# A change to a kernel

A Trainium2 kernel in raw Bass. Each change is traced through the code before it is run; then its result is given, and at the end why.

## The inputs

From the reference program:

~~~python
D_MODEL = 2048
BATCH = 1
SEQ = 256
DEPTH = 1
EPS = 1e-6
BLOCK = 128
NEG_INF = -1e30
MLA_HEADS = 8
MLA_NOPE = 128
MLA_ROPE = 64
MLA_V = 128
MLA_Q_RANK = 512
MLA_KV_RANK = 256
MLA_QK = MLA_NOPE + MLA_ROPE
ROPE_THETA = 10000.0
SWA_HEADS = 16
SWA_KV_HEADS = 2
SWA_HD = 64
SWA_GROUP = SWA_HEADS // SWA_KV_HEADS
WINDOW = 128
N_BUCKETS = 32
MAX_DISTANCE = 128
PEER_HEADS = 8
PEER_NKEYS = 128
PEER_N = PEER_NKEYS * PEER_NKEYS
PEER_DQ = 256
PEER_TOPK = 16
PEER_CHUNK = 64
MLA_OUT = MLA_HEADS * MLA_V
SWA_OUT = SWA_HEADS * SWA_HD
MIX_WIDTH = MLA_OUT + SWA_OUT
IN_SPLITS = (MLA_Q_RANK, MLA_KV_RANK, MLA_ROPE, SWA_HEADS * SWA_HD, SWA_KV_HEADS * SWA_HD, SWA_KV_HEADS * SWA_HD)
IN_COLS = sum(IN_SPLITS)
GRID_W = 64
DA_HEADS = 4
DA_HEAD_DIM = 128
DA_WIDTH = DA_HEADS * 2 * DA_HEAD_DIM
Q_BLOCK = 128
NA_HEADS = 8
NA_HEAD_DIM = 128
NA_WIDTH = NA_HEADS * NA_HEAD_DIM
NA_KH_MAX = 8
NA_KW = 16
D_FF = 4 * D_MODEL
N_BRANCHES = 2
IN_COLS_2 = sum(IN_SPLITS_2)
def setup_inputs(seed=0):
    out = dict(first_inputs(seed))
    for name, value in second_inputs(seed + 1).items():
        if name != "x":
            out[name + "_2"] = value
    return out
def setup_inputs(seed=0):
    import zlib
    import numpy as np
    out = dict(_drawn_inputs(seed))
    spreads = {}
    factors = {'swa_sinks': 2.759, 'lam_k1_2': 64.0, 'na_rpb_2': 4.796, 'lam_k2_2': 3.724}
    for name, (base, spread) in spreads.items():
        noise = np.random.default_rng([zlib.crc32(name.encode()), seed]).standard_normal(out[name].shape)
        drawn = base * np.exp(spread * noise) if base else spread * noise
        out[name] = __import__('jax').numpy.asarray(drawn.astype(out[name].dtype))
    for name, factor in factors.items():
        out[name] = (out[name] * factor).astype(out[name].dtype)
    return out
~~~

## The kernel

This version passes the check below. Parts that the changes do not touch are left out, as marked.

~~~python
import numpy as np
NPIECE = 1024
def threshold_rows():
    import math
    thr = [float(b) for b in range(17)]
    for j in range(1, 16):
        thr.append(float(math.ceil(16.0 * 8.0 ** (j / 16.0) - 1e-9)))
    thr[0] = -3.0e38
    return np.array(thr, np.float32)
def constants():
    p = np.arange(128)
    c = np.zeros((128, 882), np.float32)
# ... lines 13 to 30 left out
def build(nc, D, out):
    import math
    import concourse.bass as bass
    from concourse import mybir
    from contextlib import ExitStack
# ... lines 36 to 42 stand in the diff
            return ctx.enter_context(nc.sbuf_tensor(name, shape, dt))
        sems = {}
        def sem(name):
            if name not in sems:
                sems[name] = ctx.enter_context(nc.semaphore(name))
            return sems[name]
# ... lines 49 to 51 left out
        AA = sb("AA", [128, 16, 2, 256], f32r)
        AH, AL = AA[:, :, 0, :], AA[:, :, 1, :]
        BB = sb("BB", [128, 16, 2, 256], f32r)
        BH, BL = BB[:, :, 0, :], BB[:, :, 1, :]
        R = sb("R", [128, 2, 2048])
        Y = sb("Y", [128, 2, 2048])
# ... lines 58 to 60 left out
        C = sb("C", [128, 882])
        GC = sb("GC", [128, 92])
# ... lines 63 to 66 left out
        PS = ctx.enter_context(nc.psum_tensor("PS", [128, 8, 512], f32))
        banks = [PS[:, i, :] for i in range(8)]
        ident, causal, upper, token = C[:, 0:128], C[:, 128:256], C[:, 256:384], C[:, 384:386]
# ... lines 70 to 75 left out
        def bf(ap):
            return ap.bitcast(f32)
        def row2(a, n, src):
            return src[:, a:a + n].rearrange("p (t n) -> p t n", t=2)
        def hl(buf, k0=0):
# ... lines 81 to 138 left out
        order = []
# ... lines 140 to 176 left out
        def walk(steps):
            count, latest, passed = {}, {}, {}
            def go(step, *a):
                if step in steps:
                    steps[step](*a)
            def up(engine, name):
                count[name] = count.get(name, 0) + 1
                latest[engine] = (sem(name), count[name])
                return latest[engine]
# ... lines 186 to 196 left out
            def fresh(engine, *toks):
                need = {}
                for s, v in flat(toks):
                    if v > max(passed.get((engine, s.name), 0), need.get(s.name, (s, 0))[1]):
                        need[s.name] = (s, v)
                for name, (s, v) in need.items():
                    passed[engine, name] = v
                return list(need.values())
            def everyone():
                return list(latest.values())
# ... lines 207 to 211 left out
                return ST[:, a:a + n]
            class Slots:
                def __init__(self, items, toks=()):
                    self.free = [(i, list(toks)) for i in items]
# ... lines 216 to 221 stand in the diff
                        tasks.remove(g)
                for _ in range(n_idle):
                    if idle and next(idle[0], 1) == 1:
                        idle.pop(0)
            def take(slots):
                while not slots.free:
                    step()
                return slots.free.pop(0)
            def wait_for(slots):
                while not slots.free:
                    yield
                return slots.free.pop(0)
# ... lines 234 to 252 left out
            misc = Slots([4, 5, 6, 7])
# ... lines 254 to 268 left out
            def split_held():
                while low_held:
                    go("split_lo", low_held.pop(0))
                    up("DVE", "lo_split")
            def ensure_split(i, hold=False):
                while n_split[0] <= min(i, len(order) - 1):
                    n = n_split[0]
                    while n_load[0] <= min(n + NR - 1, len(order) - 1):
                        go("load_piece", n_load[0])
                        n_load[0] += 1
                    go("split_hi", n)
                    up("ACT", "hi_split")
                    low_held.append(n)
                    if not hold:
                        split_held()
                    n_split[0] += 1
# ... lines 285 to 290 left out
            def used_up(hold=False):
                last = up("PE", "piece_used")
                if at[0] < len(order):
                    ensure_split(at[0] + NH - 2, hold)
                return last
            def gemm(name, first, kts, lh, ll, ltok, step_idle=1, hold=0, mid=False, lead=LEAD, low_late=False):
                pair, free = take(accs)
                b = [banks[2 * pair], banks[2 * pair + 1]]
                n = kts // 2
                for c in range(n):
                    while len(ltok) < (min(c + lead, n) if c >= hold else c + 1):
                        step(0)
                    i, low = piece(name, first + c, hold=low_late)
                    high = fresh("PE", (s_hi, i + 1))
                    if mid:
                        go("mm", i, b, c, n, lh, ll, high, low, fresh("PE", ltok[c], free), (0,))
                        step(step_idle)
                        split_held()
                        go("mm", i, b, c, n, lh, ll, [], [], [], (1,))
                    else:
                        go("mm", i, b, c, n, lh, ll, high, low, fresh("PE", ltok[c], free))
                    last = used_up(low_late and not mid)
                    if c < n - 1:
# ... lines 314 to 320 stand in the diff
                for c in range(n - 3):
                    while len(ltok) < min(c + LEAD, n):
                        step(0)
                    i, low = piece(name, first + c)
                    go("mm", i, b, c, n, lh, ll, fresh("PE", (s_hi, i + 1)), low, fresh("PE", ltok[c], free))
                    used_up()
                    step()
                while len(ltok) < n:
                    step(0)
                held = [(piece(name, first + c, n - 1 - c), c) for c in range(n - 3, n)]
                for t in range(2):
                    go("mm_rows", [(i, c, split if t == 0 else []) for (i, split), c in held], t, b, n, lh, ll,
                       fresh("PE", ltok, free))
                    if t == 0:
                        last = up("PE", "rows_done")
# ... lines 336 to 342 stand in the diff
            def gemm_wide(name, units, both, toks, post, lead=2):
                taken = [take(accs) for _ in units]
                for c in range(4):
                    while len(toks) < min(2 * c + lead, 8):
                        step(0)
                    for n, (u, (pair, free)) in enumerate(zip(units, taken)):
# ... lines 349 to 355 stand in the diff
                        elif n < len(units):
                            step()
            def transposed(srcs, bank, *toks):
                go("transpose", srcs, bank, fresh("PE", toks))
                return up("PE", "transposed")
            def trans_split(src, kts, hi, lo, gcol, toks, free, done, pause=True):
                for k0 in range(0, kts, 2):
                    bank, bfree = yield from wait_for(misc)
                    tk = transposed([src(k0 + i, t) for i in range(2) for t in range(2)], bank, toks, bfree)
                    if pause:
                        yield
                    g = None if gcol is None else [gcol(k0), gcol(k0 + 1)]
                    wa = fresh("ACT", tk, free)
                    th = up("ACT", "x_hi")
                    wv = fresh("DVE", th, free)
                    go("x_split", bank, hi(k0, 2), lo(k0, 2), g, wa, wv)
                    low = up("DVE", "x_lo")
                    misc.give(bank, low)
                    done.append(low)
# ... lines 375 to 379 left out
            def norm_part(ssp, F, toks):
                s, part = stat(2), stat(2)
                go("norm_part", ssp, s, part, F, fresh("DVE", toks))
                return part, up("DVE", "norm_part")
            def norm_row(ss, F, r, part, toks):
                go("norm_row", ss, F, r, part, fresh("DVE", toks))
                return up("DVE", "row_root")
            def late_stat(ssp, F, toks, delay):
                ss, r, box = stat(2), stat(2), []
                def later():
# ... lines 390 to 395 left out
            def late_squares(src, junk, F, toks, delay):
                ss, r, box = stat(2), stat(2), []
                def later():
# ... lines 399 to 432 left out
            def rope(x, U, H, c, s, toks, room=None):
                go("rope", x, U, H, c, s, TMP if room is None else room, fresh("DVE", toks, latest["DVE"]))
                return up("DVE", "roped")
            def evac2(pair, b, last, dst, *toks, r=None):
# ... lines 437 to 442 left out
            def attend(scores, U, nk, scale, sink, pslots, blocks, pv, finish, combine=None, per_head=None, added=None, slack=0):
                bank, bfree = yield from wait_for(misc)
                tk = scores(bank, bfree)
# ... lines 446 to 475 left out
                bank, bfree = yield from wait_for(misc)
                tk = transposed([ps[:, 128 * n:128 * n + 128] for n in range(blocks)], bank, te, bfree)
# ... lines 478 to 489 left out
                bank, bfree = yield from wait_for(misc)
                tk = pv(bank, PTb[:, pt, :], [tc, bfree])
# ... lines 492 to 533 left out
            nA = []
# ... lines 535 to 547 left out
            def bias_gen():
                t2, tk, t_sel = {}, {}, {}
# ... lines 550 to 578 left out
                for n in range(8):
                    looked[n], bfree = yield from wait_for(misc)
# ... lines 581 to 614 left out
            def k_side(te=te):
# ... lines 616 to 625 left out
                for k in range(2):
                    bank, bfree = yield from wait_for(misc)
                    tk = transposed([pad[:, t, k, d] for d in range(2) for t in range(2)], bank, tn, bfree)
# ... lines 629 to 638 left out
            def kpe_side(bank=bank, last=last):
# ... lines 640 to 644 left out
                bank, bfree = yield from wait_for(misc)
                go("kpe_turn", half, bank, fresh("PE", tc, bfree))
                tk = up("PE", "kpe_turned")
# ... lines 648 to 656 left out
            def q_side(ts, te, j):
# ... lines 658 to 661 left out
                for k0 in (0, 2):
                    bank, bfree = yield from wait_for(misc)
                    tk = transposed([ts[:, t, 128 * (k0 + i):128 * (k0 + i) + 128] for i in range(2) for t in range(2)],
# ... lines 665 to 679 left out
            def swa_unit(t, h0):
                U = 2 if t else 4
# ... lines 682 to 832 left out
            def mla_unit(t, h0):
                U = 2 if t else 4
# ... lines 835 to 932 left out
            def sub_scores(c):
                i, split = piece("sub_keys", c)
                for q4 in range(2):
                    for t in range(2):
# ... lines 937 to 940 left out
                        tk = used_up() if end else up("PE", "sub_scores")
# ... lines 942 to 1015 left out
            def q_post(u, pair, last):
                qi, qfree = take(q_slots)
                go("q_low", qi, pair, fresh("ACT", last, qfree))
                tl = up("ACT", "q_low")
# ... lines 1020 to 1023 left out
                th = up("ACT", "q_hi")
# ... lines 1025 to 1033 left out
            def row_of_r2(start=everything):
# ... lines 1035 to 1038 left out
                bank, bfree = yield from wait_for(misc)
                tk = transposed([half[:, 128 * t:128 * t + 128] for t in range(2)], bank, a, bfree)
# ... lines 1041 to 1049 left out
            def u_post(u, pair, last):
                ti, tfree = take(sum_slots)
                go("gelu_low", ti, pair, fresh("ACT", last, tfree, t_row))
                tl = up("ACT", "gelu_low")
# ... lines 1054 to 1056 left out
                def later():
# ... lines 1058 to 1074 left out
            def prepare(sc):
                free = vdone.get(sc - 2)
                done = wB[sc] = []
                gated, high = {}, {}
# ... lines 1079 to 1106 left out
            nA, r_ready = [], []
            for sc in range(16):
# ... lines 1109 to 1113 left out
                for j in range(4):
# ... lines 1115 to 1117 left out
                    if sc == 15:
                        t_R = t_R + out_r
# ... lines 1120 to 1125 left out
            everything = everyone()
# ... lines 1127 to 1146 left out
            def qk_post(pair, b, last, name, dst, j, turn, mul):
                ts, free = take(rows)
                te = evac2(pair, b, last, lambda t: ts[:, t, :], free, t_r3, r=r3)
                def later():
# ... lines 1151 to 1160 left out
                    for k0 in (0, 2):
                        bank, bfree = yield from wait_for(misc)
                        tk = transposed([ts[:, t, 128 * (k0 + i):128 * (k0 + i) + 128] for i in range(2) for t in range(2)],
# ... lines 1164 to 1190 left out
            def na_unit(h):
# ... lines 1192 to 1204 left out
                def masked_first():
# ... lines 1206 to 1208 left out
                    yield from attend(scores, 2, 256, 1.0, None, pslots, 4, pv, finish,
                                      added=(lambda u: nbs[h % 2][:, 256 * u:256 * u + 256].rearrange("p (s k) -> p s k", s=2),
# ... lines 1211 to 1267 left out
            nC = []
# ... lines 1269 to 1284 left out
            branch_read = last
            everything = everyone()
            go("load_post", "post_mix", fresh("POOL", everything))
            t_gw = landing("post_landed")
            n_sq = [0]
            t_sq = []
            def square(x, acc, toks, scale=1.0):
                wa = fresh("ACT", toks, latest["ACT"])
                go("junk_square", junks[n_sq[0] % 4], x, acc, scale, wa)
                n_sq[0] += 1
                return up("ACT", "junk_square")
            def weigh(j, ty, t_gw, ssy):
                c = slice(512 * j, 512 * j + 512)
                for t in range(2):
                    a = square(Y[:, t, c], ssy[:, t, j:j + 1], [ty, everything, t_r4], r4[:, t:t + 1])
                    t_sq.append(a)
                    go("scaled_gain", Y[:, t, c], Y[:, t, c], c, r4[:, t:t + 1], fresh("DVE", a, t_gw))
# ... lines 1302 to 1308 stand in the diff
                        wa = fresh("ACT", tk, branch_read)
                        th = up("ACT", "x_hi")
                        wv = fresh("DVE", th, branch_read)
# ... lines 1312 to 1318 stand in the diff
                        a.append(up("DVE", "post_add"))
                    ready.append(a)
                    turned.append([])
                    for k0 in (4 * j, 4 * j + 2):
                        bank, bfree = yield from wait_for(misc)
# ... lines 1324 to 1333 stand in the diff
                while len(turned) < 8:
                    yield
                for j in range(4):
                    for t in range(2):
                        t_R.append(square(R[:, t, 512 * j:512 * j + 512], ssr[:, t, j:j + 1], ready[j]))
                    yield
                go("norm_stat", ssr, ss4, 2048, r4, fresh("DVE", t_R))
# ... lines 1341 to 1344 left out
            ssy = stat(8).rearrange("p (t c) -> p t c", t=2)
            t_gain, row_ends, r_mix = [], [], stat(2)
            def weighed_rows(j):
                c = slice(512 * j, 512 * j + 512)
# ... lines 1349 to 1358 stand in the diff
                    pair, b, last = gemm("w_out_2", 8 * j, 16, BH, BL, nC)
                    for t in range(2):
# ... lines 1361 to 1369 stand in the diff
            up_free = everything
            t_R = []
            go("load_post", "post_mlp", fresh("POOL", everything))
            t_gw = landing("post_landed")
            z_slots = Slots(range(4), everything)
            wB, vdone = {s: [] for s in range(8)}, {}
            ss4, r4, t_r4 = stat(2), stat(2), []
            tasks.append(mlp_squares(r_ready, nA))
            def up_post(u, pair, last):
                zi, zfree = take(z_slots)
                go("up_low", zi, pair, fresh("ACT", last, zfree))
                tl = up("ACT", "up_low")
                go("up_sum", zi, pair, fresh("DVE", tl))
# ... lines 1383 to 1385 left out
                def later():
# ... lines 1387 to 1392 left out
                    th = up("ACT", "square_hi")
# ... lines 1394 to 1427 left out
            for s in range(9):
# ... lines 1429 to 1435 left out
                for j in range(4):
                    if d == 7 and j == 3:
                        part, t_part = norm_part(ssy[:, :, 0:3], 2048, t_sq[-6:])
# ... lines 1439 to 1454 left out
        def tensor_program(e):
            def mm(outp, l, r, start, stop):
                return e.matmul(outp, l, r, start=start, stop=stop)
            def consts(wpe, wact=(), wdve=()):
                for mark in wpe:
                    e.wait_ge(*mark)
            def gemm_piece(i, b, c, n, lh, ll, high, low, free, kks=(0, 1)):
# ... lines 1462 to 1477 left out
                for kk in kks:
                    kt = 2 * c + kk
                    w = slice(512 * kk, 512 * kk + 512)
                    for t in range(2):
                        a = slice(128 * t, 128 * t + 128)
                        last = mm(b[t][:, :], lh[:, kt, a], wlo[:, s, w], False, kt == 2 * n - 1)
                if kks[-1] == 1:
                    last.then_inc(s_used, 1)
            def gemm_rows(held, t, b, n, lh, ll, free):
                for mark in free:
                    e.wait_ge(*mark)
                a = slice(128 * t, 128 * t + 128)
                for i, c, split in held:
                    s = i % NH
                    for mark in split:
                        e.wait_ge(*mark)
                    for kk in range(2):
                        kt = 2 * c + kk
                        w = slice(512 * kk, 512 * kk + 512)
                        mm(b[t][:, :], lh[:, kt, a], whi[:, s, w], False, False)
                        high = mm(b[t][:, :], ll[:, kt, a], whi[:, s, w], False, False)
                        last = mm(b[t][:, :], lh[:, kt, a], wlo[:, s, w], False, kt == 2 * n - 1)
                    if t == 1:
                        high.then_inc(s_hi_used, 1)
# ... lines 1502 to 1514 stand in the diff
                        w = slice(256 * kk + 128 * m, 256 * kk + 128 * m + 128)
                        last = mm(b[m][:, :], whi[:, s, w], x, kt == 0, False)
                last.then_inc(s_hi_used, 1)
                for mark in low:
                    e.wait_ge(*mark)
                for kk in range(4):
                    kt = 4 * c + kk
                    for m in range(2):
# ... lines 1523 to 1528 stand in the diff
                for n, s in enumerate(srcs):
                    last = e.transpose(banks[bank][:, 128 * n:128 * n + 128], s, ident)
                last.then_inc(sem("transposed"), 1)
            def bias_mm(bank, slot, parts, ready):
                for mark in ready:
                    e.wait_ge(*mark)
                for k in range(8):
                    for i, part in enumerate(parts):
                        last = mm(banks[bank][:, 64 * k:64 * k + 64], OH[slot][:, k, :], part, i == 0, i == 2)
                last.then_inc(sem("bias_looked_up"), 1)
            def kpe_mm(i, bank, split, free):
# ... lines 1540 to 1544 left out
                o = banks[bank][0:64, 0:256]
                for kt in range(16):
                    w = slice(64 * kt, 64 * kt + 64)
                    mm(o, whi[:, s, w], AH[:, kt, :], kt == 0, False)
                    high = mm(o, whi[:, s, w], AL[:, kt, :], False, False)
                    last = mm(o, wlo[:, s, w], AH[:, kt, :], False, kt == 15)
                high.then_inc(s_hi_used, 1)
# ... lines 1552 to 1567 left out
            def swa_pv(bank, pt, h0, U, nk, ready):
# ... lines 1569 to 1575 left out
                last.then_inc(sem("weighed"), 1)
# ... lines 1577 to 1591 left out
            def mla_pv(bank, pt, h0, U, nk, ready):
# ... lines 1593 to 1600 left out
                last.then_inc(sem("weighed"), 1)
            def sub_scores(i, c, q4, t, bank, end, split, ready):
# ... lines 1603 to 1607 left out
                for m in range(4):
# ... lines 1609 to 1613 left out
                    high = mm(o, AL[:, hp, a], whi[:, s, w], False, False)
                    last = mm(o, AH[:, hp, a], wlo[:, s, w], False, True)
                if end:
                    high.then_inc(s_hi_used, 1)
# ... lines 1618 to 1625 left out
            def da_pv(bank, pt, h, ready):
                for mark in ready:
                    e.wait_ge(*mark)
                for kb in range(2):
                    last = mm(banks[bank][:, 0:256], pt[:, 128 * kb:128 * kb + 128],
                              VA[:, kb, 256 * h:256 * h + 256], kb == 0, kb == 1)
                last.then_inc(sem("weighed"), 1)
            def na_scores(bank, h, ready):
                for mark in ready:
                    e.wait_ge(*mark)
                for t in range(2):
                    last = mm(banks[bank][:, 256 * t:256 * t + 256], QN[:, h, 128 * t:128 * t + 128], KN[:, h, :], True, True)
                last.then_inc(sem("scores"), 1)
            def na_pv(bank, pt, h, ready):
                for mark in ready:
                    e.wait_ge(*mark)
                for t in range(2):
                    for kb in range(2):
                        last = mm(banks[bank][:, 128 * t:128 * t + 128],
# ... lines 1645 to 1651 stand in the diff
        def scalar_program(e):
            def act(o, x, func, name, **kw):
                e.activation(o, x, func, **kw).then_inc(sem(name), 1)
            def consts(wpe, wact, wdve):
                for mark in wact:
                    e.wait_ge(*mark)
            def prime(s):
                e.wait_ge(sem("prime"), 1)
                e.activation(s[:, 1:2], s[:, 0:1], ACT.Copy)
            def split_hi(n):
# ... lines 1662 to 1665 left out
                e.activation(whi[:, n % NH, :], raw[:, n % NR, :], ACT.Copy).then_inc(s_hi, 1)
            def x_square(j, ssx, landed, _):
                c = slice(512 * j, 512 * j + 512)
                for mark in landed:
                    e.wait_ge(*mark)
                act(Y[:, 0, c], R[:, 0, c], ACT.Square, "x_square_a", accum_out=ssx[:, 0, j:j + 1])
            def x_split(bank, hi, lo, g, ready, _):
                for mark in ready:
                    e.wait_ge(*mark)
                b = banks[bank][:, :].rearrange("p (k n) -> p k n", k=2)
                if g is None:
                    act(hi, b, ACT.Copy, "x_hi")
                else:
                    e.activation(hi[:, 0:1, :], b[:, 0:1, :], ACT.Copy, scale=g[0])
                    act(hi[:, 1:2, :], b[:, 1:2, :], ACT.Copy, "x_hi", scale=g[1])
            def row_squares(s0, s1, j0, j1, ss, F, r, ready, _, __):
# ... lines 1682 to 1684 left out
            def group_squares(x, t, ss, ready):
                for mark in ready:
                    e.wait_ge(*mark)
                act(TMP[:, :], x[:, t, :], ACT.Square, "group_square", accum_out=ss[:, t:t + 1])
            def head_square(tmp, x, ready):
# ... lines 1690 to 1695 stand in the diff
                act(d0, b[0][:, :], ACT.Copy, "out_a", scale=1.0 if r is None else r[:, 0:1])
            def row_exp(s, U, nk, ps, nm, sm, scale, per_head, ready):
                for mark in ready:
                    e.wait_ge(*mark)
                for u in range(U):
                    last = e.activation(ps[:, u * nk:(u + 1) * nk], s[:, u * nk:(u + 1) * nk], ACT.Exp,
                                        bias=nm[:, u:u + 1], scale=scale if per_head is None else per_head[:, u:u + 1],
                                        accum_out=sm[:, u:u + 1])
                last.then_inc(sem("row_exp"), 1)
# ... lines 1705 to 1708 left out
            def copy_pt(pt, bank, blocks, ready):
                for mark in ready:
                    e.wait_ge(*mark)
                act(PTb[:, pt, 0:128 * blocks], banks[bank][:, 0:128 * blocks], ACT.Copy, "pt_a")
# ... lines 1713 to 1754 left out
            def sub_out(c, q4, t, bank, r, ready):
# ... lines 1756 to 1758 left out
                act(SC[:, t, h0:h0 + 4, :], banks[bank][:, :].rearrange("p (h n) -> p h n", h=4), ACT.Copy, "sub_out",
                    scale=r[:, t:t + 1])
# ... lines 1761 to 1787 left out
            def cols(dst, bank, mul, ready):
                for mark in ready:
                    e.wait_ge(*mark)
                act(dst, banks[bank][:, :].rearrange("p (k n) -> p k n", k=2), ACT.Copy, "cols", scale=mul)
            def da_out(bank, h, t, ready):
                for mark in ready:
                    e.wait_ge(*mark)
                act(QA[:, 2 * h:2 * h + 2, 128 * t:128 * t + 128],
                    banks[bank][:, 0:256].rearrange("p (c n) -> p c n", c=2), ACT.Copy, "da_out")
            def gate_sigmoid(j, b, r, ready):
                for mark in ready:
                    e.wait_ge(*mark)
                e.activation(gate[j][:, 0, :], b[0][:, :], ACT.Sigmoid, scale=r[:, 0:1])
                act(gate[j][:, 1, :], b[1][:, :], ACT.Sigmoid, "gate_sigmoid", scale=r[:, 1:2])
            def junk_square(junk, x, acc, scale, ready):
                for mark in ready:
                    e.wait_ge(*mark)
                act(junk, x, ACT.Square, "junk_square", scale=scale, accum_out=acc)
            def up_low(zi, pair, ready):
                for mark in ready:
                    e.wait_ge(*mark)
                act(zs[zi].rearrange("p (m n) -> p m n", m=2), PS[:, 2 * pair:2 * pair + 2, 256:512], ACT.Copy, "up_low")
            def square_hi(zi, k, ready):
                for mark in ready:
# ... lines 1812 to 1818 stand in the diff
                  "gelu": gelu, "r2_row": r2_row, "gelu_low": gelu_low,
                  "expert_hi": expert_hi, "lam_exp": lam_exp, "cols": cols, "da_out": da_out,
                  "gate_sigmoid": gate_sigmoid,
                  "junk_square": junk_square, "up_low": up_low, "square_hi": square_hi})
        def vector_program(e):
            at, turn = [0], [0]
# ... lines 1825 to 1827 left out
            def root(ss, n, F, y, mul=1.0, plus=None):
                w = RT[:, turn[0] % 2, 0:2 * n].rearrange("p (a n) -> p a n", a=2)
                turn[0] += 1
                x, a = [w[:, i, :] for i in range(2)]
                first = mul * 9.0 / 64.0
# ... lines 1833 to 1837 left out
                then(e.tensor_scalar(y.bitcast(i32), x.bitcast(i32), -0.5,
                                     1597463007.0 - 1.0e5 + math.log2(first) * 2.0 ** 23, ALU.mult, ALU.add))
# ... lines 1840 to 1851 left out
            def consts(wpe, wact, wdve):
                for mark in wdve:
                    e.wait_ge(*mark)
            def split_lo(n):
# ... lines 1856 to 1858 left out
                e.tensor_tensor(wlo[:, n % NH, :], raw[:, n % NR, :], bf(whi[:, n % NH, :]), ALU.subtract).then_inc(s_lo, 1)
# ... lines 1860 to 1871 left out
            def norm_part(ssp, s, part, F, ready):
# ... lines 1873 to 1876 left out
                e.tensor_scalar(part, s, 1.0 / F, 1e-6, ALU.mult, ALU.add).then_inc(sem("norm_part"), 1)
            def norm_row(ss, F, r, part, ready):
                for mark in ready:
                    e.wait_ge(*mark)
                root(ss, 1, F, r, 1.0, part).then_inc(sem("row_root"), 1)
# ... lines 1882 to 1890 left out
            def x_split(bank, hi, lo, g, _, ready):
# ... lines 1892 to 1894 left out
                if g is None:
                    e.tensor_tensor(lo, b, bf(hi), ALU.subtract).then_inc(sem("x_lo"), 1)
                else:
# ... lines 1898 to 1900 left out
                    last.then_inc(sem("x_lo"), 1)
            def head_sum(tmp, U, ss, ready):
# ... lines 1903 to 1905 left out
            def head_root(ss, U, L, mul, r, ready):
                for mark in ready:
                    e.wait_ge(*mark)
                root(ss, 2 * U, L, r, mul).then_inc(sem("head_root"), 1)
            def head_scale(x, U, L, r, ready):
# ... lines 1911 to 1914 left out
            def rope(x, U, H, c, s, room, ready):
# ... lines 1916 to 1922 left out
                for i in range(2):
                    e.tensor_tensor(a[:, :, i, :], x[:, :, i, :], cb, ALU.mult)
                    last = e.tensor_tensor(b[:, :, i, :], x[:, :, 1 - i, :], sn, ALU.mult)
                then(last)
# ... lines 1927 to 1932 stand in the diff
                if r is None:
                    e.tensor_copy(d1, b[1][:, :]).then_inc(sem("out_v"), 1)
                else:
                    e.tensor_scalar(d1, b[1][:, :], r[:, 1:2], None, ALU.mult).then_inc(sem("out_v"), 1)
            def row_max(bank, U, nk, m, nm, sink, scale, per_head, ready):
                for mark in ready:
                    e.wait_ge(*mark)
                then(e.tensor_reduce(m, banks[bank][:, 0:U * nk].rearrange("p (u k) -> p u k", u=U), AX.X, ALU.max))
# ... lines 1941 to 1944 left out
                if per_head is None:
                    last = e.tensor_scalar(nm, m, -scale, None, ALU.mult)
# ... lines 1947 to 1949 left out
            def biased_max(bank, U, nk, added, ps, m, nm, sink, ready):
# ... lines 1951 to 1962 left out
            def sink_gap(es, sink, m, ready):
                for mark in ready:
                    e.wait_ge(*mark)
                e.tensor_tensor(es, sink, m, ALU.subtract).then_inc(sem("sink_gap"), 1)
# ... lines 1967 to 1973 left out
            def copy_pt(pt, bank, blocks, ready):
                for mark in ready:
                    e.wait_ge(*mark)
                e.tensor_copy(PTb[:, pt, 0:128 * blocks], banks[bank][:, 0:128 * blocks]).then_inc(sem("pt_v"), 1)
# ... lines 1978 to 2016 left out
            def angles(pf, ready):
# ... lines 2018 to 2031 left out
                for bits in (8, 19, 30, None):
                    if bits is None:
                        part = rest
                    else:
                        part = math.floor(rest * 2.0 ** (bits - 3)) / 2.0 ** (bits - 3)
# ... lines 2037 to 2121 left out
            def q_lo(u, qi, ready):
# ... lines 2123 to 2125 left out
                e.tensor_tensor(AL[:, k, :], qsum[qi].rearrange("p (m n) -> p m n", m=2), bf(AH[:, k, :]),
                                ALU.subtract).then_inc(sem("q_lo"), 1)
# ... lines 2128 to 2150 left out
            def gate_gap(hs, ready):
                for mark in ready:
                    e.wait_ge(*mark)
                e.tensor_tensor(idg[2].rearrange("p (h k) -> p h k", h=8)[:, hs], W2[:, hs],
                                W2[:, hs, 0:1].to_broadcast([128, 4, 16]), ALU.subtract).then_inc(sem("gate_gap"), 1)
# ... lines 2156 to 2228 left out
            def expert_lo(sc, k0, ready):
# ... lines 2230 to 2232 left out
                e.tensor_tensor(AL[:, o:o + 2, :], glt[sc % 2][:, 256 * k0:256 * k0 + 512].rearrange("p (k n) -> p k n", k=2),
                                bf(AH[:, o:o + 2, :]), ALU.subtract).then_inc(sem("expert_lo"), 1)
# ... lines 2235 to 2249 left out
            def da_combine(ps, ri, rl, lam, ready):
# ... lines 2251 to 2256 left out
                e.scalar_tensor_tensor(out=ps[:, 0:256], in0=ps[:, 0:256], scalar=ri[:, 0:1], in1=ps[:, 256:512],
                                       op0=ALU.mult, op1=ALU.subtract).then_inc(sem("da_combined"), 1)
# ... lines 2259 to 2303 left out
                last.then_inc(sem("gate_sum"), 1)
            def post_gain(o, x, c, ready):
                for mark in ready:
                    e.wait_ge(*mark)
                e.tensor_tensor(o, x, grow[:, c], ALU.mult).then_inc(sem("post_gain"), 1)
            def post_add(t, c, r, x, ready):
                for mark in ready:
                    e.wait_ge(*mark)
                e.scalar_tensor_tensor(out=R[:, t, c], in0=x[:, t, c], scalar=r[:, t:t + 1], in1=R[:, t, c], op0=ALU.mult,
                                       op1=ALU.add).then_inc(sem("post_add"), 1)
            def scaled_gain(o, x, c, r, ready):
                for mark in ready:
                    e.wait_ge(*mark)
                e.scalar_tensor_tensor(out=o, in0=x, scalar=r, in1=grow[:, c], op0=ALU.mult,
                                       op1=ALU.mult).then_inc(sem("post_gain"), 1)
# ... lines 2319 to 2332 left out
            def square_lo(zi, k, ready):
                for mark in ready:
                    e.wait_ge(*mark)
                e.tensor_tensor(BL[:, k:k + 2, :], zs[zi].rearrange("p (m n) -> p m n", m=2), bf(BH[:, k:k + 2, :]),
                                ALU.subtract).then_inc(sem("square_lo"), 1)
            def down_row(b, t, c, ready):
                for mark in ready:
                    e.wait_ge(*mark)
                e.tensor_tensor(Y[:, t, c], Y[:, t, c], b[t][:, :], ALU.add).then_inc(sem("down_add"), 1)
            def down_add(b, c, ready):
                for mark in ready:
                    e.wait_ge(*mark)
                for t in range(2):
# ... lines 2346 to 2352 stand in the diff
                  "k_scale": k_scale, "k_rows": k_rows, "spread_kpe": spread_kpe, "residual": residual,
                  "scaled_residual": scaled_residual, "group_root": group_root, "q_sum": q_sum, "q_lo": q_lo, "top16": top16, "i16_cast": i16_cast, "candidates": candidates,
                  "gate_gap": gate_gap, "gate_norm": gate_norm, "rank_halves": rank_halves, "rank_match": rank_match,
                  "rank_pick": rank_pick, "rank_sum": rank_sum, "expert_ids": expert_ids,
# ... lines 2357 to 2359 left out
                  "down_row": down_row, "post_gain": post_gain, "post_add": post_add, "relu_square": relu_square,
                  "scaled_gain": scaled_gain, "row_squared": row_squared, "up_sum": up_sum, "square_lo": square_lo,
                  "down_add": down_add})
        def gpsimd_program(e):
            def prime(s):
                e.memset(s, 1.0).then_inc(sem("prime"), 1)
            def load_inputs(BD):
                e.dma_start(GC[:, :], D["gain_cols"]).then_inc(sem("gain_cols_landed"), 16)
                e.dma_start(POS[:, :], D["pos"]).then_inc(sem("pos_landed"), 16)
                e.dma_start(C[:, 834:882], D["consts"][:, 834:882]).then_inc(sem("freq_landed"), 16)
# ... lines 2370 to 2375 left out
            def reload_x(ready):
                for mark in ready:
                    e.wait_ge(*mark)
                e.dma_start(R[:, :, :], x_v).then_inc(sem("x_again"), 16)
# ... lines 2380 to 2417 left out
        def sync_program(e):
            def load_inputs(_):
                e.dma_start(ident, D["consts"][:, 0:128]).then_inc(sem("ident_landed"), 16)
            def load_x(j):
                c = slice(512 * j, 512 * j + 512)
                e.dma_start(R[:, :, c], x_v[:, :, c]).then_inc(sem(f"x_landed{j}"), 16)
            def load_consts():
                e.dma_start(C[:, 128:834], D["consts"][:, 128:834]).then_inc(sem("consts_landed"), 16)
# ... lines 2426 to 2440 left out
            def store(j, t, ready):
# ... lines 2442 to 2444 left out
                e.dma_start(out_v[:, t, c], R[:, t, c]).then_inc(sem(f"out_stored{2 * j + t}"), 16)
# ... lines 2446 to 2453 left out
        def _(e):
            sync_program(nc.sync)
        @block.gpsimd
        def _(e):
            gpsimd_program(nc.gpsimd)
        @block.scalar
        def _(e):
            scalar_program(nc.scalar)
        @block.vector
        def _(e):
            vector_program(nc.vector)
        @block.tensor
        def _(e):
# ... lines 2467 to 2486 left out
    I = {k: np.asarray(v) for k, v in inputs.items()}
# ... lines 2488 to 2548 left out
~~~

## The check

Each version is built for the chip and then run in the instruction-level simulator with its race detector on. The run must end, and the outputs must be finite and agree with the reference within bounds. A version can fail by a data race, a semaphore race, a deadlock, NaN or inf, wrong values, a read of memory that it has not written, or a refusal by the build. The simulator fills memory that was never written with NaN and refuses most reads of bytes that still belong to an earlier tile.

## Change 1, to the kernel above

~~~diff
--- before.py
+++ after.py
@@ -36,7 +36,7 @@
     f32, f32r = mybir.dt.float32, mybir.dt.float32r
     i32, u32, b16 = mybir.dt.int32, mybir.dt.uint32, mybir.dt.bfloat16
     ALU, ACT, AX = mybir.AluOpType, mybir.ActivationFunctionType, mybir.AxisListType
-    LEAD, LEADT = 3, 4
+    LEAD, LEADT, WARM_JOINT = 3, 4, 7
     NR, NH, NST = 5, 3, 1112
     with ExitStack() as ctx:
         def sb(name, shape, dt=f32):
@@ -216,6 +216,10 @@
                 def give(self, item, *toks):
                     self.free.append((item, list(toks)))
             tasks, idle = [], []
+            def keep_warm(n):
+                bank, bfree = misc.free.pop(0)
+                go("warm", bank, n, fresh("PE", bfree))
+                misc.give(bank, up("PE", "warmed"))
             def step(n_idle=1):
                 for g in list(tasks):
                     if next(g, 1) == 1:
@@ -314,7 +318,7 @@
                         step(step_idle)
                     split_held()
                 return pair, b, last
-            def gemm_rows(name, first, kts, lh, ll, ltok, after):
+            def gemm_rows(name, first, kts, lh, ll, ltok, after, late_split=False):
                 pair, free = take(accs)
                 b = [banks[2 * pair], banks[2 * pair + 1]]
                 n = kts // 2
@@ -336,7 +340,7 @@
                     else:
                         for _ in held:
                             last = up("PE", "piece_used")
-                        if at[0] < len(order):
+                        if at[0] < len(order) and not late_split:
                             ensure_split(at[0])
                     after(t, b, last)
                 return pair, b, last
@@ -349,7 +353,8 @@
                         i, low = piece(name, 4 * u + c)
                         high = fresh("PE", (s_hi, i + 1))
                         b = [banks[2 * pair], banks[2 * pair + 1]]
-                        go("mm_wide", i, b, c, both, high, low, fresh("PE", toks[2 * c:2 * c + 2], free))
+                        go("mm_wide", i, b, c, both, high, low, fresh("PE", toks[2 * c], free),
+                           fresh("PE", toks[2 * c + 1]))
                         last = used_up()
                         if c == 3:
                             post(u, pair, last)
@@ -1302,7 +1307,7 @@
                     a = up("DVE", "post_gain")
                 return a
             def mix_residual(r, tr, toks, lastR, ready, done):
-                turned = []
+                turned = [None]
                 def split(j):
                     for k0, bank, tk in turned[j]:
                         g = [GC[:, 70 + k0 + i:71 + k0 + i] for i in range(2)]
@@ -1312,7 +1317,8 @@
                         go("x_split", bank, AH[:, k0:k0 + 2, :], AL[:, k0:k0 + 2, :], g, wa, wv)
                         done.append(up("DVE", "x_lo"))
                         misc.give(bank, done[-1])
-                for j in range(4):
+                ensure_split(at[0] + 1)
+                for j in range(1, 4):
                     a = []
                     for t in range(2):
                         go("post_add", t, slice(512 * j, 512 * j + 512), r, Y, fresh("DVE", tr, toks, lastR))
@@ -1324,10 +1330,7 @@
                         tk = transposed([R[:, t, 128 * (k0 + i):128 * (k0 + i) + 128] for i in range(2) for t in range(2)],
                                         bank, a, bfree)
                         turned[-1].append((k0, bank, tk))
-                    if j == 0:
-                        ensure_split(at[0] + 1)
-                    else:
-                        yield
+                    yield
                     split(j)
                     yield
             def mlp_squares(ready, turned):
@@ -1349,10 +1352,45 @@
                 def after(t, b, last):
                     go("post_gain", Y[:, t, c], b[t][:, :], c, fresh("DVE", last, t_gw, everything))
                     t_gain.append(up("DVE", "post_gain"))
-                    a = square(b[t][:, :], ssy[:, t, j:j + 1], [t_gain[-1], everything])
+                    a = square(b[t][:, :], ssy[:, t, j:j + 1], [last, everything])
                     t_sq.append(a)
                     if j == 3:
                         row_ends.append(norm_row(ssy[:, t, 3:4], 2048, r_mix[:, t:t + 1], part[:, t:t + 1], [a, t_part]))
+                return after
+            nA, r_ready, added = [], [], []
+            def first_add(t):
+                go("post_add", t, slice(0, 512), r_mix, Y, fresh("DVE", row_ends[t], t_gain, t_R))
+                added.append(up("DVE", "post_add"))
+            def first_turn(weighed):
+                def turn(t):
+                    bank, bfree = take(misc)
+                    return bank, transposed([R[:, t, 128 * k:128 * k + 128] for k in range(4)], bank, added[t], bfree)
+                def high(t, k0, bank, tk):
+                    go("half_hi", bank, t, k0, fresh("ACT", tk, branch_read))
+                    return up("ACT", "x_hi")
+                def low(t, k0, bank, th):
+                    go("half_lo", bank, t, k0, fresh("DVE", th, branch_read))
+                    return up("DVE", "x_lo")
+                def after(t, b, last):
+                    if t == 0:
+                        weighed(t, b, last)
+                        first_add(0)
+                        return
+                    bank0, tk = turn(0)
+                    weighed(t, b, last)
+                    keep_warm(WARM_JOINT)
+                    th = [high(0, k0, bank0, tk) for k0 in (0, 2)]
+                    ensure_split(at[0], True)
+                    first_add(1)
+                    bank1, tk = turn(1)
+                    for k0 in (0, 2):
+                        tl = low(0, k0, bank0, th[k0 // 2])
+                    misc.give(bank0, tl)
+                    for k0 in (0, 2):
+                        nA.append(low(1, k0, bank1, high(1, k0, bank1, tk)))
+                    misc.give(bank1, nA[-1])
+                    split_held()
+                    r_ready.append(list(added))
                 return after
             for j in range(4):
                 if j < 3:
@@ -1361,9 +1399,8 @@
                         weighed_rows(j)(t, b, last)
                 else:
                     part, t_part = norm_part(ssy[:, :, 0:3], 2048, t_sq)
-                    pair, b, last = gemm_rows("w_out_2", 8 * j, 16, BH, BL, nC, weighed_rows(j))
+                    pair, b, last = gemm_rows("w_out_2", 8 * j, 16, BH, BL, nC, first_turn(weighed_rows(j)), True)
                 accs.give(pair, t_gain[-2:], t_sq[-2:])
-            nA, r_ready = [], []
             everything = everyone()
             finish_tasks()
             tasks.append(mix_residual(r_mix, row_ends, t_gain, t_R, r_ready, nA))
@@ -1502,13 +1539,16 @@
                         last.then_inc(s_used, 1)
                 if t == 0:
                     last.then_inc(sem("rows_done"), 1)
-            def wide_piece(i, b, c, both, high, low, free):
+            def wide_piece(i, b, c, both, high, low, free, second):
                 s = i % NH
                 for mark in free:
                     e.wait_ge(*mark)
                 for mark in high:
                     e.wait_ge(*mark)
                 for kk in range(4):
+                    if kk == 2:
+                        for mark in second:
+                            e.wait_ge(*mark)
                     kt = 4 * c + kk
                     x = both[:, kt, :, :].rearrange("p a n -> p (a n)")
                     for m in range(2):
@@ -1523,6 +1563,12 @@
                         w = slice(256 * kk + 128 * m, 256 * kk + 128 * m + 128)
                         last = mm(b[m][:, 0:256], wlo[:, s, w], both[:, kt, 0, :], False, kt == 15)
                 last.then_inc(s_used, 1)
+            def warm(bank, n, ready):
+                for mark in ready:
+                    e.wait_ge(*mark)
+                for _ in range(n):
+                    last = mm(banks[bank][:, 0:256], ident, C[:, 0:256], True, True)
+                last.then_inc(sem("warmed"), 1)
             def transpose(srcs, bank, ready):
                 for mark in ready:
                     e.wait_ge(*mark)
@@ -1645,7 +1691,7 @@
                                   pt[:, 256 * t + 128 * kb:256 * t + 128 * kb + 128],
                                   VN[:, kb, 128 * h:128 * h + 128], kb == 0, kb == 1)
                 last.then_inc(sem("weighed"), 1)
-            walk({"consts": consts, "mm": gemm_piece, "mm_rows": gemm_rows, "mm_wide": wide_piece, "transpose": transpose, "bias_mm": bias_mm,
+            walk({"consts": consts, "warm": warm, "mm": gemm_piece, "mm_rows": gemm_rows, "mm_wide": wide_piece, "transpose": transpose, "bias_mm": bias_mm,
                   "kpe_mm": kpe_mm, "kpe_turn": kpe_turn, "swa_scores": swa_scores, "swa_pv": swa_pv,
                   "mla_scores": mla_scores, "mla_pv": mla_pv, "sub_scores": sub_scores,
                   "da_scores": da_scores, "da_pv": da_pv, "na_scores": na_scores, "na_pv": na_pv})
@@ -1690,6 +1736,13 @@
                 for mark in ready:
                     e.wait_ge(*mark)
                 act(tmp, x, ACT.Square, "head_square")
+            def half_hi(bank, t, k0, ready):
+                for mark in ready:
+                    e.wait_ge(*mark)
+                for k in (k0, k0 + 1):
+                    last = e.activation(AH[:, k, 128 * t:128 * t + 128], banks[bank][:, 128 * k:128 * k + 128], ACT.Copy,
+                                        scale=GC[:, 70 + k:71 + k])
+                last.then_inc(sem("x_hi"), 1)
             def evac2(b, d0, d1, r, ready, _):
                 for mark in ready:
                     e.wait_ge(*mark)
@@ -1812,7 +1865,7 @@
                     e.wait_ge(*mark)
                 act(BH[:, k:k + 2, :], zs[zi].rearrange("p (m n) -> p m n", m=2), ACT.Copy, "square_hi")
             walk({"prime": prime, "consts": consts, "split_hi": split_hi, "x_square": x_square, "x_split": x_split, "row_squares": row_squares,
-                  "group_squares": group_squares, "head_square": head_square, "evac2": evac2, "row_exp": row_exp,
+                  "group_squares": group_squares, "head_square": head_square, "half_hi": half_hi, "evac2": evac2, "row_exp": row_exp,
                   "sink_exp": sink_exp, "copy_pt_a": copy_pt, "rope_tables": rope_tables, "scaled_cols": scaled_cols,
                   "kpe_out": kpe_out, "kpe_in": kpe_in, "squares": squares,
                   "residual_square": residual_square, "q_low": q_low, "q_hi": q_hi, "sub_out": sub_out, "gate_exp": gate_exp,
@@ -1927,6 +1980,15 @@
                 e.wait_ge(s_vec, at[0])
                 e.tensor_tensor(x[:, :, 0, :], a[:, :, 0, :], b[:, :, 0, :], ALU.subtract)
                 e.tensor_tensor(x[:, :, 1, :], a[:, :, 1, :], b[:, :, 1, :], ALU.add).then_inc(sem("roped"), 1)
+            def half_lo(bank, t, k0, ready):
+                for mark in ready:
+                    e.wait_ge(*mark)
+                for k in (k0, k0 + 1):
+                    a = slice(128 * t, 128 * t + 128)
+                    last = e.scalar_tensor_tensor(out=AL[:, k, a], in0=banks[bank][:, 128 * k:128 * k + 128],
+                                                  scalar=GC[:, 70 + k:71 + k], in1=bf(AH[:, k, a]), op0=ALU.mult,
+                                                  op1=ALU.subtract)
+                last.then_inc(sem("x_lo"), 1)
             def evac2(b, d0, d1, r, _, ready):
                 for mark in ready:
                     e.wait_ge(*mark)
@@ -2346,7 +2408,7 @@
                     last = e.tensor_tensor(Y[:, t, c], Y[:, t, c], b[t][:, :], ALU.add)
                 last.then_inc(sem("down_add"), 1)
             walk({"consts": consts, "split_lo": split_lo, "x_square": x_square, "norm_stat": norm_stat, "norm_part": norm_part, "norm_row": norm_row, "row_squares": row_squares,
-                  "x_split": x_split, "head_sum": head_sum, "head_root": head_root, "head_scale": head_scale, "rope": rope, "evac2": evac2,
+                  "x_split": x_split, "head_sum": head_sum, "head_root": head_root, "head_scale": head_scale, "rope": rope, "half_lo": half_lo, "evac2": evac2,
                   "row_max": row_max, "biased_max": biased_max, "sink_gap": sink_gap, "row_inv": row_inv, "copy_pt_v": copy_pt, "above": above, "above_sel": above_sel, "table_steps": table_steps, "mask_parts": mask_parts,
                   "bias_mask": bias_mask, "angles": angles, "pad_k": pad_k, "swa_out": swa_out,
                   "mla_out": mla_out, "gain_rows": gain_rows, "gain_row": gain_row, "q_scale": q_scale,
~~~

### Trace

1. Hunks in order.
- `WARM_JOINT = 7` is a constant.
- `keep_warm` pops a misc bank (4 to 7), emits "warm" and gives the bank back with sem "warmed".
- `gemm_rows` gains `late_split`, which skips `ensure_split(at[0])`.
- `gemm_wide` splits the `toks` wait in two.
- `mix_residual` starts at j = 1 with `turned = [None]`.
- `weighed_rows.after` lets the square wait on `last` instead of `t_gain[-1]`.
- `first_add` and `first_turn` move column block 0 (R columns 0:512, AH/AL k 0..3) into the last w_out_2 GEMM.
- `wide_piece` takes `second`.
- The new `warm`, `half_hi` and `half_lo` are registered on PE, ACT and DVE.

2. Wide GEMM waits. With lead = 2 the loop holds until `len(toks) >= 2c+2`, so `toks[2*c+1]` exists at c = 0 (index 1) and at c = 3 (index 7). Piece c uses kt = 4c..4c+3. The first token covers kt 4c and 4c+1, and the second covers 4c+2 and 4c+3. `if kk == 2` places the second wait before kt 4c+2, and the low pass comes later on the same in-order PE queue. For the second unit `fresh` returns nothing for these two tokens, because the first unit already waited. This closes.

3. Does nA still carry eight entries in k order? `first_turn` appends only the t = 1 lows: low(1,0) for k 0,1 and low(1,2) for k 2,3. The t = 0 lows are issued before these on DVE with the same sem "x_lo". A wait for the later count therefore covers them. Then j = 1, 2, 3 each append two, giving 8. `while len(turned) < 8` ends. `r_ready` gets `list(added)` as entry 0, so `ready[j]` in `mlp_squares` lines up. `turned[1]` is the first appended list after `None`. This closes.

4. Could the new order deadlock?
- PE issues rows t = 0 (rows_done), rows t = 1, transposes of R row 0 (waiting on added[0]), warm, then transposes of row 1 (waiting on added[1]).
- DVE issues post_gain 0, row root 0, post_add 0, post_gain 1, row root 1, post_add 1, four half_lo, then split_lo.
- ACT issues square 0, square 1, two half_hi for t = 0, split_hi, then two half_hi for t = 1.
- added[0] needs square 0 and rows_done, both ahead of the transposes. added[1] needs square 1 and row 1, which do not need the transposes.
- split_hi needs slots freed by rows t = 1, which also come earlier on PE. The held split_lo is emitted by `split_held()` before the end.

No cycle appears in these lists.

5. `misc.free.pop(0)` has no wait if the list is empty. bank0 is taken just before, so two of the four banks must be free at that point. By then all of nC has been produced, since `while len(ltok) < n` has ended. Which tasks remain is in left-out lines, so this is only a possibility.

6. The new operands.
- half_hi reads `banks[bank][:, 128*k:128*k+128]` with k 0..3, which are columns 0:512. The transposes fill the same columns in srcs order.
- The gains `GC[:, 70+k]` match those in `split`.
- half_lo has one PSUM input plus SBUF operands, within the one-PSUM-input rule.
- warm writes 256 fp32 columns from `C[:, 0:256]`, within one bank. Columns 128:256 come from `load_consts`, whose wait on PE is in a left-out line; it lies very early in the kernel.
- AH writes wait on `branch_read`, as the replaced writes did.

post_add 0 waits on row_ends[0], t_gain and t_R, so r_mix[:, 0:1] and Y are complete before it reads them.

7. PSUM access in `after`. Two instructions read b[t]: `go("post_gain", Y[:, t, c], b[t][:, :], ...)` on DVE and `square(b[t][:, :], ...)` on ACT. Is anything left between them? Before, the square waited on `t_gain[-1]`, the semaphore of post_gain itself. Now `wa` is built from `[last, everything]` and `latest["ACT"]`.

`last` is a PE token (rows_done or piece_used). `everything` was taken before these GEMMs, and `latest["ACT"]` is an ACT token. None of them covers the current post_gain. post_gain waits on `last`, `t_gw` and `everything`, and on no square of the same bank.

8. First trip: j = 0, t = 0. The GEMM ends and `last` rises. DVE starts reading 512 columns of banks[2*pair], and ACT starts reading the same 512 columns of the same bank, both released by the same PE count. For t = 1 it is the other bank of the pair, again with both readers. j = 1 and 2 repeat this. At j = 3, t = 0, both are released by rows_done.

ACT and DVE differ only in queue backlog, so overlap is the expected case. The Trainium skill's PSUM page states that two engines on one bank and quadrant at once raise PSUM_COLLISION, reads against reads included, with ScalarE-read against VectorE-read measured on every run. It also says the hardware does not arbitrate.

9. Is there more of the same kind? For bank0, `th` is built from high(0,0) and high(0,2). low(0,0) waits only on th[0], so it could read columns 0:256 while half_hi(0,2) reads columns 256:512 of that bank. However, low(0,0) sits behind post_add 1 on DVE, so overlap there is less likely.

For bank1 the loop issues high(1,0), low(1,0), high(1,2), low(1,2). low(1,0) waits on high(1,0), while high(1,2) on ACT waits on the transposes and `branch_read` only. So high(1,2) runs beside low(1,0) on bank1. Disjoint columns do not help, since the rule goes by bank and quadrant. The replaced `x_split` made DVE wait until both ACT activations of its bank had finished.

10. Do the other PSUM readers keep apart? evac2 gives b[0] to ACT and b[1] to DVE. up_sum waits on up_low. These stay separated, and no printed line restores the order removed in step 7. The bank release `accs.give(pair, t_gain[-2:], t_sq[-2:])` covers both readers for the next PE write, so no write races with a read.

11. Weighing. The counts, indices, queue order and new operands hold. The one order lost is between ACT and DVE reads of the same PSUM bank, at every t of w_out_2 and again on bank0 and bank1 in `first_turn`. No value depends on it in a model without collisions, so a check that tracks only conflicts involving a write would let it through. Under the bank rule as stated it is a bank conflict, met first at j = 0, t = 0. The forecast is a bank conflict, with real doubt because both sides only read.

Verdict before the run: it fails with a data race (chance of passing: 45 in 100).

### Result

The version failed with a data race.

~~~text
PsumBankConflict: PSUM bank conflict (core 0): DVE READ(PS) and the earlier Activation READ(PS) both use PSUM bank 0, partitions 0-31, and nothing orders them: the earlier instruction is Activation instruction #1421 and engine DVE is only synchronized with Activation instructions through #1420.
Prior Instruction I-7921 : ACT Activation wait:S[gate_sum]>=4 out=[dt.float32@M_set+10240:[[12288, 128], [1, 512]], dt.float32@ST_set+951:[[1112, 128], [1, 1]]] in=[dt.float32@PS_set:[[4096, 128], [1, 512]], 0, 1, 0] func=ActivationFunctionType.Square  update:S[junk_square]++1
Current Instruction I-14530 : DVE TensorTensor wait:S[gate_sum]>=4 out=[dt.float32@Y_set:[[4096, 128], [1, 512]]] in=[dt.float32@PS_set:[[4096, 128], [1, 512]], dt.float32@M_set+8192:[[12288, 128], [1, 512]]] op=AluOpType.mult  update:S[post_gain]++1
~~~

## Trying a fix

Steps 7 and 8: Activation #1421 (I-7921, the square) and DVE I-14530 (`post_gain`) read bank 0 at j = 0, t = 0; DVE is synchronized only through #1420. Restoring `t_gain[-1]` orders them. Step 9's slips on bank0 and bank1 need each low after both highs.

~~~diff
--- before.py
+++ after.py
@@ -1353,5 +1353,5 @@
                     go("post_gain", Y[:, t, c], b[t][:, :], c, fresh("DVE", last, t_gw, everything))
                     t_gain.append(up("DVE", "post_gain"))
-                    a = square(b[t][:, :], ssy[:, t, j:j + 1], [last, everything])
+                    a = square(b[t][:, :], ssy[:, t, j:j + 1], [t_gain[-1], everything])
                     t_sq.append(a)
                     if j == 3:
@@ -1385,8 +1385,9 @@
                     bank1, tk = turn(1)
                     for k0 in (0, 2):
-                        tl = low(0, k0, bank0, th[k0 // 2])
+                        tl = low(0, k0, bank0, th[-1])
                     misc.give(bank0, tl)
+                    th = [high(1, k0, bank1, tk) for k0 in (0, 2)]
                     for k0 in (0, 2):
-                        nA.append(low(1, k0, bank1, high(1, k0, bank1, tk)))
+                        nA.append(low(1, k0, bank1, th[-1]))
                     misc.give(bank1, nA[-1])
                     split_held()
~~~

Each square now follows `post_gain` on its bank, and each `half_lo` waits for both `half_hi` calls on its bank. No new cycle appears: `post_gain` needs no square of its own row, and no `half_hi` needs a low of the same bank. The counts stay equal and `nA` still gains two tokens. What remains is a fault hidden behind the first, perhaps in the warm matmul's operands or in left-out task code. Chance of passing: 87 in 100.

The patched version passed the check.

The pass confirms that restoring `t_gain[-1]` removes the reported conflict. It does not prove the bank0 and bank1 edits apart, and the patched version was not run on a chip. The patch cures the fault. It gives up the square running beside `post_gain`, and on bank0 and bank1 `half_hi` beside `half_lo`. At j = 3, `post_gain` could instead wait for the square, which `norm_row` needs; that order also keeps the two reads apart.

## Why change 1 failed

Two engines on one PSUM bank and the same 32-partition quadrant need an order, reads included. The rule is from the Trainium skill's PSUM page, and the check applies it. Before the change, the wait on `t_gain[-1]` kept the square behind `post_gain`, and `x_split` kept DVE behind both ACT passes of its bank. A run on a chip would be harmed where the accesses overlap (not run): an error, and mostly wrong data for the readers.

The trace in hindsight. The forecast was right. Steps 7 and 8 decided it, and they hold. The result settles the doubt in step 11: the checker does object to two reads.

Step 9's bank0 and bank1 pairs are not in the message; they follow from the same rule. The patched version has neither, as each low waits for `th[-1]`, the later of the two ACT passes.

Steps 5 and 6 leaned in places on left-out lines: the free misc banks and the constants' wait on PE. The patched version keeps `keep_warm` and its pop, and passed.

To carry over. When a wait on another engine's completion is replaced by a wait on the shared producer, check whether both engines touch the same PSUM bank and 32-partition quadrant; on trn2 two reads there need an order too.
